# A change to a kernel

A Trainium2 kernel in raw Bass. Each change is traced through the code before it is run; then its result is given, and at the end why.

## The inputs

From the reference program:

~~~python
D_MODEL = 2048
BATCH = 1
SEQ = 1024
DEPTH = 1
FOX_HEADS = 8
FOX_HEAD_DIM = 128
FOX_WIDTH = FOX_HEADS * FOX_HEAD_DIM
SWA_Q_HEADS = 16
SWA_KV_HEADS = 4
SWA_HEAD_DIM = 64
SWA_GROUP = SWA_Q_HEADS // SWA_KV_HEADS
SWA_WIDTH = SWA_Q_HEADS * SWA_HEAD_DIM
SWA_KV_WIDTH = SWA_KV_HEADS * SWA_HEAD_DIM
WINDOW = 128
Q_BLOCK = 128
LN_EPS = 1e-5
NEG_INF = -1e30
DEEPNORM_ALPHA = (2.0 * DEPTH) ** 0.25
DEEPNORM_BETA = (8.0 * DEPTH) ** -0.25
_SPLIT_SIZES = (FOX_WIDTH, FOX_WIDTH, FOX_WIDTH, FOX_HEADS,
                SWA_WIDTH, SWA_KV_WIDTH, SWA_KV_WIDTH,
                FOX_WIDTH, SWA_WIDTH,
                D_MODEL, D_MODEL)
IN_WIDTH = sum(_SPLIT_SIZES)
SPLIT_IDX = tuple(int(v) for v in np.cumsum(_SPLIT_SIZES)[:-1])
kernel_name = "hybrid_fox_swa_gated_deepnorm_adaln"
_drawn_inputs = setup_inputs
def setup_inputs(seed: int = 0) -> dict:
    key = jax.random.key(seed)
    ks = jax.random.split(key, 13)
    f32 = jnp.float32
    nrm = lambda k, shape, s: jax.random.normal(k, shape, f32) * s
    x = nrm(ks[0], (BATCH, SEQ, D_MODEL), 1.0)
    c = nrm(ks[1], (BATCH, D_MODEL), 1.0)
    w_ada = nrm(ks[2], (DEPTH, D_MODEL, 3 * D_MODEL), 0.5 * D_MODEL ** -0.5)
    b_ada = nrm(ks[3], (DEPTH, 3 * D_MODEL), 0.02)
    w_in = nrm(ks[4], (DEPTH, D_MODEL, IN_WIDTH), D_MODEL ** -0.5)
    b_f = jnp.linspace(2.0, 7.0, FOX_HEADS, dtype=f32)[None, :] + nrm(ks[5], (DEPTH, FOX_HEADS), 0.1)
    attn_sinks = nrm(ks[6], (DEPTH, SWA_Q_HEADS), 1.0)
    w_br_fox = nrm(ks[7], (DEPTH, FOX_WIDTH, D_MODEL), DEEPNORM_BETA * FOX_WIDTH ** -0.5)
    w_br_swa = nrm(ks[8], (DEPTH, SWA_WIDTH, D_MODEL), DEEPNORM_BETA * SWA_WIDTH ** -0.5)
    w_out = nrm(ks[9], (DEPTH, D_MODEL, D_MODEL), DEEPNORM_BETA * D_MODEL ** -0.5)
    ln_g = 1.0 + nrm(ks[10], (DEPTH, D_MODEL), 0.02)
    ln_b = nrm(ks[11], (DEPTH, D_MODEL), 0.02)
    return {"x": x, "c": c, "w_ada": w_ada, "b_ada": b_ada, "w_in": w_in, "b_f": b_f,
            "attn_sinks": attn_sinks, "w_br_fox": w_br_fox, "w_br_swa": w_br_swa,
            "w_out": w_out, "ln_g": ln_g, "ln_b": ln_b}
def setup_inputs(seed=0):
    import zlib
    import numpy as np
    out = dict(_drawn_inputs(seed))
    spreads = {}
    factors = {'b_ada': 8.0, 'b_f': 29.96, 'attn_sinks': 24.304, 'ln_g': 8.201, 'ln_b': 8.327}
    for name, (base, spread) in spreads.items():
        noise = np.random.default_rng([zlib.crc32(name.encode()), seed]).standard_normal(out[name].shape)
        drawn = base * np.exp(spread * noise) if base else spread * noise
        out[name] = __import__('jax').numpy.asarray(drawn.astype(out[name].dtype))
    for name, factor in factors.items():
        out[name] = (out[name] * factor).astype(out[name].dtype)
    return out
~~~

## The kernel

This version passes the check below. Parts that the changes do not touch are left out, as marked.

~~~python
from contextlib import ExitStack
import concourse.bass as bass
from concourse import mybir
F32 = mybir.dt.float32
F32R = mybir.dt.float32r
ALU = mybir.AluOpType
ACT = mybir.ActivationFunctionType
AX = mybir.AxisListType
ds = bass.ds
P = 128
D = 2048
SEQ = 1024
HALF = 512
KD = D // P
FOX_HEADS = 8
FOX_WIDTH = 1024
# ... lines 17 to 19 left out
SWA_WIDTH = 1024
LN_EPS = 1e-5
NEG = -1e30
FAR = 1e34
ALPHA = 2.0 ** 0.25
COL_FLOG = 3 * FOX_WIDTH
# ... lines 26 to 31 left out
B_FV = B_FK + FOX_WIDTH // P
B_G = B_FV + FOX_WIDTH // P
B_M = B_G + (FOX_WIDTH + SWA_WIDTH) // P
BLOCKS = B_M + 2 * D // P
ADA_DVE = 6
MMS = 48
TAIL = 2 * BLOCKS
class Steps:
    def __init__(self, eng, sem):
        self.eng, self.sem, self.total, self.base, self.n = eng, sem, 0, 0, 0
    def enter(self, before=0):
        self.base, self.n = self.total + before, 0
    def leave(self, steps, times=1, per=None):
        assert self.n == (steps // times if per is None else per), (self.n, steps, times)
        self.total += steps
# ... lines 47 to 50 left out
def build(nc, x, c, w_ada, b_ada, w_in, b_f, attn_sinks, w_br_fox, w_br_swa, w_out, ln_g, ln_b, out):
    x2 = x.rearrange("a (t p) d -> p (a t) d", p=P)
    out2 = out.rearrange("a (t p) d -> p (a t) d", p=P)
    ada_v = w_ada.rearrange("a (p k) n -> p (a k) n", p=P)
    w_in_v = w_in.rearrange("a (k p) n -> p (a k) n", p=P)
    wbf_v = w_br_fox.rearrange("a (k p) n -> p (a k) n", p=P)
    wbs_v = w_br_swa.rearrange("a (k p) n -> p (a k) n", p=P)
    w_out_v = w_out.rearrange("a (k p) n -> p (a k) n", p=P)
    proj_d = nc.dram_tensor("proj_scratch", (BLOCKS, P, SEQ), F32).ap()
    o_d = nc.dram_tensor("o_scratch", (KD, P, SEQ), F32).ap()
# ... lines 61 to 64 left out
    with ctx:
        def sem(name):
            return ctx.enter_context(nc.semaphore(name))
        def psum(name, shape):
            return ctx.enter_context(nc.psum_tensor(name, shape, F32))
        def sb(name, shape, dt=F32, scope=ctx):
            return scope.enter_context(nc.sbuf_tensor(name, shape, dt))
        w_raw = sb("w_raw", [P, 2, 1024])
        w_hi = sb("w_hi", [P, 2, 1024], F32R)
        w_lo = sb("w_lo", [P, 2, 1024], F32R)
        chunk_loaded = [sem("chunk_loaded_0"), sem("chunk_loaded_1")]
        chunk_hi = sem("chunk_hi")
        chunk_lo = sem("chunk_lo")
        chunk_used = sem("chunk_used")
        dve_step = sem("dve_step")
        act_step = sem("act_step")
        def load_chunk(sp, n, slot, source, first=False):
            if not first:
                sp.wait_ge(chunk_lo, n - 1)
            dst = w_raw[:, slot, :].rearrange("p (k n) -> p k n", k=source.shape[1])
            sp.dma_start(dst, source).then_inc(chunk_loaded[slot], 16)
        def split_hi(act, n, slot, loads):
            act.wait_ge(chunk_loaded[slot], 16 * loads)
            if not (isinstance(n, int) and n < 2):
                act.wait_ge(chunk_used, n - 1)
            nc.scalar.copy(w_hi[:, slot, :], w_raw[:, slot, :]).then_inc(chunk_hi, 1)
        def split_lo(dve, n, slot):
            dve.wait_ge(chunk_hi, n + 1)
            nc.vector.tensor_tensor(w_lo[:, slot, :], w_raw[:, slot, :], w_hi[:, slot, :].bitcast(F32),
                                    ALU.subtract).then_inc(chunk_lo, 1)
        main = ExitStack()
        with main:
            psums = ExitStack()
            main.enter_context(psums)
            def pst(name, shape):
                return psums.enter_context(nc.psum_tensor(name, shape, F32))
# ... lines 101 to 193 left out
            ada_read = sem("ada_read")
# ... lines 195 to 256 left out
            def _(sp):
                def load_ada(j, slot):
                    for s in range(2):
                        sp.dma_start(ada_raw[:, slot, :, s, :],
                                     ada_v[:, :, ds(s * D + j * P, P)]).then_inc(ada_loaded[slot], 16)
                sp.dma_start(x_t[:, 0, :], x2[:, 0, :]).then_inc(x_loaded[0], 16)
                sp.dma_start(c_sb[:, 0:KD], c.rearrange("a (p k) -> p (a k)", p=P)).then_inc(c_loaded, 16)
                sp.dma_start(ada_rows[:], b_ada[0, 0:2 * D].rearrange("(r p) -> r p", p=P)).then_inc(c_loaded, 16)
# ... lines 265 to 267 left out
                with sp.Fori(1, 4) as g:
                    for t in range(2):
                        sp.wait_ge(ada_done, 2 * g + (t - 1))
                        load_ada(2 * g + t, t)
# ... lines 272 to 285 stand in the diff
                    sp.wait_ge(proj_stored[s], 16)
                sp.dma_start(fg[0][:], proj_d[0, 0:FOX_HEADS, :]).then_inc(fg_loaded, 16)
                sp.dma_start(bf_c[:], b_f.rearrange("a h -> h a"), allow_slow_non_contiguous=True).then_inc(fg_loaded, 16)
# ... lines 289 to 303 left out
                with sp.Fori(0, 2) as g:
                    with sp.Fori(0, 4) as m:
                        for par in range(2):
# ... lines 307 to 312 left out
                            t0 = (2 * m + par) * P
# ... lines 314 to 341 left out
            def _(pool):
# ... lines 343 to 348 left out
                for q in range(4):
                    own(nc.gpsimd.affine_select(out=head_sel[:], in_=head_sel[:], compare_op=ALU.not_equal, fill=1.0,
                                                base=-32 * q, pattern=[[-1, FOX_HEADS]], channel_multiplier=1))
# ... lines 352 to 373 left out
                own(nc.gpsimd.affine_select(out=dist[:, 1, :], in_=dist[:, 1, :], compare_op=ALU.is_ge, fill=FAR,
                                            base=0, pattern=[[-1, P]], channel_multiplier=1))
                nc.gpsimd.affine_select(out=dist[:, 0, :], in_=dist[:, 0, :], compare_op=ALU.is_gt, fill=FAR,
                                        base=0, pattern=[[1, P]], channel_multiplier=-1).then_inc(consts, 1)
# ... lines 378 to 390 left out
            def _(act):
                def ada_row_out(j, slot, first=False):
                    act.wait_ge(ada_done, j + 1)
                    if not first:
                        act.wait_ge(ada_turned, j - 1)
                    nc.scalar.copy(ada_row[:, slot, :], (adaP if slot else oP)[0:1, 0:2 * P]
                                   ).then_inc(ada_row_ready, 1)
# ... lines 398 to 406 left out
                def modulate(j):
                    act.wait_ge(ada_read, j + 1)
                    nc.scalar.activation(xnT[:, ds(j, 1), :], xnT[:, ds(j, 1), :], ACT.Identity,
                                         bias=ada_s[:, ds(j, 1), 0:1].rearrange("p a s -> p (a s)"),
                                         scale=ada_s[:, ds(j, 1), 1:2].rearrange("p a s -> p (a s)")
                                         ).then_inc(mod_ready, 1)
                    act.wait_ge(mod_ready, j + 1)
                    nc.scalar.copy(h_hi[:, ds(j, 1), :], xnT[:, ds(j, 1), :]).then_inc(h_hi_ready, 1)
                for slot in range(2):
                    x_step(slot, slot, first=True)
# ... lines 417 to 432 stand in the diff
                    if half == 0:
                        act.wait_ge(half0_done, b + 1)
                    else:
                        act.wait_ge(chunk_used, 2 * b + 2)
                    if not isinstance(b, int):
                        act.wait_ge(proj_stored[half], 16 * b)
                    nc.scalar.copy(stage[:, half, :], projP[:, half, :]).then_inc(proj_copied, 1)
                    act.wait_ge(proj_copied, 2 * b + (half + 1))
# ... lines 441 to 451 stand in the diff
                act.wait_ge(fg_neg, 1)
                nc.scalar.activation(fg[2][:], fg[1][:], ACT.Exp).then_inc(fg_exp, 1)
# ... lines 454 to 456 left out
                nc.scalar.activation(cum_k[0:FOX_HEADS, :], fg[4][:], ACT.Copy, scale=-1.0).then_inc(cum_hi, 1)
                nc.scalar.copy(cum_q[64:64 + FOX_HEADS, :], fg[4][:]).then_inc(cum_hi, 1)
# ... lines 459 to 497 left out
                with act.Fori(0, FOX_HEADS) as h:
                    def q_high(i):
                        act.wait_ge(f_q_loaded[i % 2], 64 * h + 16 * (i // 2 + 1))
                        act.wait_ge(f_qk, 8 * h + i)
                        nc.scalar.activation(fq_hi[:], fq_raw[:, i % 2, :], ACT.Copy,
                                             scale=float(P) ** -0.5).then_inc(f_q_hi, 1)
# ... lines 504 to 512 left out
                    for i in range(8):
# ... lines 514 to 517 left out
                        nc.scalar.activation(fp_w[:, 0:i + 1, :].rearrange("p j t -> p (j t)"),
                                             sP[:, :, :].rearrange("p a t -> p (a t)")[:, 0:(i + 1) * P], ACT.Exp,
                                             bias=neg_max[:, 0:1], accum_out=row_sum[:, 0:1]).then_inc(f_exp, 1)
# ... lines 521 to 543 left out
            def _(dve):
# ... lines 545 to 591 left out
                def h_low(j):
                    dve.wait_ge(h_hi_ready, j + 1)
                    nc.vector.tensor_tensor(h_lo[:, ds(j, 1), :], xnT[:, ds(j, 1), :],
                                            h_hi[:, ds(j, 1), :].bitcast(F32), ALU.subtract).then_inc(h_ready, 1)
                XS = 6 + ADA_DVE - 1
                own.enter()
                for slot in range(2):
                    x_step(slot, slot, 1, first=True)
                own.leave(2 * XS)
                with dve.Fori(0, 3) as g:
                    own.enter(2 * XS * g)
# ... lines 603 to 608 stand in the diff
                    for slot in range(2):
                        j = 2 * g + (slot + 8)
# ... lines 611 to 621 left out
                own.leave(2 * AS)
                for j in range(KD - 2, KD):
                    ada_take(j, j % 2)
# ... lines 625 to 633 stand in the diff
                z, a, e, t, acc = [f[:] for f in fg]
                dve.wait_ge(fg_loaded, 32)
                dve.wait_ge(consts, 1)
                own.enter()
                own(nc.vector.tensor_scalar(z, z, bf_c[:, 0:1], None, ALU.add))
# ... lines 639 to 782 left out
            def _(pe):
# ... lines 784 to 828 left out
                        x_turn(2 * g + slot, slot)
                with pe.Fori(4, KD // 2) as g:
# ... lines 831 to 836 stand in the diff
                        if n == 0:
                            pe.wait_ge(chunk_lo, 2 * b + (e + 1))
                        if n % 24 == 0 and e == 0 and not isinstance(b, int):
                            pe.wait_ge(proj_copied, 2 * b + (half - 1))
                        if isinstance(b, int) and half == 0 and part == 0:
# ... lines 842 to 864 left out
                with pe.Fori(0, 2) as g:
                    with pe.Fori(0, 4) as m:
                        for par in range(2):
                            u = 8 * g + 2 * m + par
                            b = u + B_G
                            def scores(e):
# ... lines 871 to 874 left out
                                for i in range(4):
                                    dst = sP[:, i // 2, 2 * P * (i % 2):2 * P * (i % 2 + 1)]
# ... lines 877 to 914 left out
                with pe.Fori(0, FOX_HEADS) as h:
# ... lines 916 to 922 left out
                    for i in range(8):
                        b = 4 * h + (B_M + i // 2)
                        e = i % 2
                        first = 18 if i == 0 else 0
# ... lines 927 to 932 left out
                        for a in range(i // 4 + 1):
                            c0, c1 = a * HALF, min((a + 1) * HALF, (i + 1) * P)
                            dst = sP[:, a, 0:c1 - c0]
# ... lines 936 to 954 left out
                        for j in range(i + 1):
                            for part, (v, w) in enumerate(((fv_hi, fpT_hi), (fv_hi, fpT_lo), (fv_lo, fpT_hi))):
                                last = nc.tensor.matmul(oP[:, 0:P], v[:, j, :], w[:, j, :],
                                                        start=(j == 0 and part == 0), stop=(j == i and part == 2))
                        last.then_inc(f_pv, 1)
# ... lines 960 to 986 stand in the diff
            og_g = sem("og_g")
            og_hi_ready = sem("og_hi_ready")
            og_ready = sem("og_ready")
            aux_loaded = sem("aux_loaded")
            sg_ready = sem("sg_ready")
            y_read = sem("y_read")
            t_ready = sem("t_ready")
            mg_hi_ready = sem("mg_hi_ready")
            mg_ready = sem("mg_ready")
            gate_loaded2 = sem("gate_slice_loaded")
            z_x = sem("z_x_loaded")
# ... lines 998 to 1003 stand in the diff
            ln_loaded = sem("ln_loaded")
            ln_done = sem("ln_done")
# ... lines 1006 to 1039 stand in the diff
                        sp.wait_ge(out_stored, 64)
                    for tb in range(4):
                        sp.dma_start(z[:, tb, :], x2[:, 4 * H + tb, :]).then_inc(z_x, 16)
                    with sp.Fori(0, 4) as cg:
# ... lines 1044 to 1049 stand in the diff
                                             ).then_inc(gate_loaded2, 16)
                            if H == 0 and kk % 2 == 1:
                                k = 4 * cg + kk // 2
                                sp.wait_ge(sg_ready, KD)
                                sp.wait_ge(og_ready, k + KD)
# ... lines 1055 to 1067 stand in the diff
                        for tb in range(4):
                            nc.gpsimd.tensor_scalar(z[:, tb, cols], z[:, tb, cols], z_mv[:, tb, 0:1],
                                                    z_sm[:, 3, tb:tb + 1], ALU.subtract, ALU.mult
                                                    ).then_inc(pool_step2, 1)
                        pool.wait_ge(ln_loaded, 32 * cs + (128 * H + 32))
                        for tb in range(4):
                            pool.wait_ge(pool_step2, 8 * cs + (32 * H + 1 + tb))
                            nc.gpsimd.tensor_tensor(z[:, tb, cols], z[:, tb, cols], lng[:], ALU.mult
                                                    ).then_inc(pool_step2, 1)
                        for tb in range(4):
                            pool.wait_ge(pool_step2, 8 * cs + (32 * H + 5 + tb))
                            nc.gpsimd.tensor_tensor(z[:, tb, cols], z[:, tb, cols], lnb[:], ALU.add
# ... lines 1080 to 1112 stand in the diff
                            if not (last and kk == 7):
                                split_hi(act, c + 1, (kk + 1) % 2, 4 * cg + (TAIL // 2 + 32 * H + 17 + (kk + 1) // 2))
                            if H == 0 and kk % 2 == 1:
                                k = 4 * cg + kk // 2
                                act.wait_ge(aux_loaded, 32 * k + (32 * KD + 32))
                                nc.scalar.activation(sg[:, 0, :], aux[:, 1, :], ACT.Sigmoid).then_inc(sg_ready, 1)
                                act.wait_ge(og_t, k + (KD + 1))
                                nc.scalar.copy(og_hi[:, ds(k, 1), :].rearrange("p a t -> p (a t)"), aux[:, 0, :]
                                               ).then_inc(og_hi_ready, 1)
                    with act.Fori(0, 4 - H) as cg:
# ... lines 1123 to 1175 stand in the diff
                                    og_hi[:, ds(k, 1), :].bitcast(F32).rearrange("p a t -> p (a t)"),
                                    ALU.subtract).then_inc(og_ready, 1)
                        cols = ds(cg * HALF, HALF)
                        dve.wait_ge(gate_loaded2, 16 * cg + (64 * H + 16))
                        dve.wait_ge(z_x, 64 * (H + 1))
                        for tb in range(4):
                            if tb < 3:
# ... lines 1183 to 1240 stand in the diff
                                    pe.wait_ge(z_read, 4 * cg + (16 * H + tb + 1))
                                for k2 in range(2):
                                    for part, (m, w) in enumerate(((mg_hi, w_hi), (mg_hi, w_lo), (mg_lo, w_hi))):
                                        last = nc.tensor.matmul(
                                            zP[:, tb, :], m[:, 2 * kk + k2, tb * P:(tb + 1) * P],
# ... lines 1246 to 1267 left out
~~~

## The check

Each version is built for the chip and then run in the instruction-level simulator with its race detector on. The run must end, and the outputs must be finite and agree with the reference within bounds. A version can fail by a data race, a semaphore race, a deadlock, NaN or inf, wrong values, a read of memory that it has not written, or a refusal by the build. The simulator fills memory that was never written with NaN and refuses most reads of bytes that still belong to an earlier tile.

## Change 1, to the kernel above

~~~diff
--- before.py
+++ after.py
@@ -272,14 +272,14 @@
                         sp.wait_ge(x_turned, 4 * (2 * g + (t - 1)))
                         sp.dma_start(x_t[:, t, :], x2[:, ds(2 * g + t, 1), :]
                                      .rearrange("p a d -> p (a d)")).then_inc(x_loaded[t], 16)
+                def block_in(b, col, first=False):
+                    for kh in range(2):
+                        load_chunk(sp, 2 * b + kh, kh, w_in_v[:, 8 * kh:8 * kh + 8, ds(col, P)], first)
+                block_in(0, COL_FLOG, first=True)
                 with sp.Fori(4, KD // 2) as g:
                     for t in range(2):
                         sp.wait_ge(ada_done, 2 * g + (t - 1))
                         load_ada(2 * g + t, t)
-                def block_in(b, col, first=False):
-                    for kh in range(2):
-                        load_chunk(sp, 2 * b + kh, kh, w_in_v[:, 8 * kh:8 * kh + 8, ds(col, P)], first)
-                block_in(0, COL_FLOG, first=True)
                 with sp.Fori(B_SQ, B_FQ) as b:
                     block_in(b, COL_REST + P * (b - 1))
                 for s in range(2):
@@ -417,16 +417,18 @@
                 with act.Fori(1, 4) as g:
                     for slot in range(2):
                         x_step(2 * g + slot, slot)
+                for e in range(2):
+                    split_hi(act, e, e, 1)
                 act.wait_ge(xt_copied, 32)
                 with act.Fori(4, 7) as g:
                     for slot in range(2):
                         j = 2 * g + slot
-                        ada_row_out(j, slot)
                         modulate(2 * (j - 8))
                         modulate(2 * (j - 8) + 1)
+                        ada_row_out(j, slot)
                 for slot in range(2):
+                    modulate(KD - 4 + slot)
                     ada_row_out(KD - 2 + slot, slot)
-                    modulate(KD - 4 + slot)
                 modulate(KD - 2)
                 modulate(KD - 1)
                 def copy_proj(b, half):
@@ -441,11 +443,11 @@
                     dst = proj_d[ds(b, 1), :, half * HALF:(half + 1) * HALF].rearrange("a p t -> p (a t)")
                     act.dma_start(dst, stage[:, half, :]).then_inc(proj_stored[half], 16)
                 def proj_step(b):
-                    split_hi(act, 2 * b + 1, 1, b + 1)
+                    if not isinstance(b, int):
+                        split_hi(act, 2 * b + 1, 1, b + 1)
                     split_hi(act, 2 * b + 2, 0, b + 2)
                     copy_proj(b, 0)
                     copy_proj(b, 1)
-                split_hi(act, 0, 0, 1)
                 proj_step(0)
                 with act.Fori(B_SQ, B_FQ) as b:
                     proj_step(b)
@@ -603,6 +605,8 @@
                     for slot in range(2):
                         x_step(2 * g + (slot + 2), slot, g + 2)
                 own.leave(6 * XS, 3)
+                for e in range(2):
+                    split_lo(dve, e, e)
                 AS = ADA_DVE - 1
                 with dve.Fori(0, 3) as g:
                     own.enter(2 * AS * g)
@@ -625,9 +629,9 @@
                 for j in range(KD - 2, KD):
                     h_low(j)
                 def proj_step(b):
-                    split_lo(dve, 2 * b + 1, 1)
+                    if not isinstance(b, int):
+                        split_lo(dve, 2 * b + 1, 1)
                     split_lo(dve, 2 * b + 2, 0)
-                split_lo(dve, 0, 0)
                 proj_step(0)
                 with dve.Fori(B_SQ, B_FQ) as b:
                     proj_step(b)
@@ -831,6 +835,7 @@
                     for slot in range(2):
                         ada_chunk(2 * g + slot, slot, g + 1)
                 ada_turn(KD - 1, 1)
+                pe.wait_ge(ada_read, KD)
                 def proj(b, e, lo=0, hi=MMS):
                     for n in range(lo, hi):
                         half, k, part = n // 24, n // 3 % 8, n % 3
@@ -960,27 +965,29 @@
         with ExitStack() as last_part:
             def sb2(name, shape, dt=F32):
                 return sb(name, shape, dt, last_part)
-            yP = last_part.enter_context(nc.psum_tensor("yP", [P, 2, HALF], F32))
+            yP = last_part.enter_context(nc.psum_tensor("yP", [P, 4, HALF], F32))
             zP = last_part.enter_context(nc.psum_tensor("zP", [P, 4, HALF], F32))
+            with ExitStack() as late:
+                lng_all = sb("lng_all", [P, D], F32, late)
+                lnb_all = sb("lnb_all", [P, D], F32, late)
             og_hi = sb2("og_hi", [P, KD, HALF], F32R)
             og_lo = sb2("og_lo", [P, KD, HALF], F32R)
             with ExitStack() as early:
+                g_in = sb("g_in", [P, KD, HALF], F32, early)
                 o_in = sb("o_in", [P, KD, HALF], F32, early)
-                early_pad = sb("early_pad", [P, KD, HALF], F32, early)
-                g_in = sb("g_in", [P, KD, HALF], F32, early)
             mg_hi = sb2("mg_hi", [P, KD, HALF], F32R)
             mg_lo = sb2("mg_lo", [P, KD, HALF], F32R)
             z = sb2("z", [P, 4, D])
             aux = sb2("aux", [P, 2, HALF])
             sg = sb2("sg", [P, 2, HALF])
-            ta = sb2("ta", [P, HALF])
-            tb_ = sb2("tb", [P, HALF])
+            z_tmp = sb2("z_tmp", [P, 4, HALF])
+            ta, tb_ = z_tmp[:, 0, :], z_tmp[:, 1, :]
             gate_sl = sb2("gate_sl", [P, HALF])
             lng = sb2("lng", [P, HALF])
             lnb = sb2("lnb", [P, HALF])
             z_bn = sb2("z_bn", [P, 4, 4, 6])
             z_mv = sb2("z_mv", [P, 4, 2])
-            z_sm = sb2("z_sm", [P, 4, 4])
+            z_sm = sb2("z_sm", [P, 6, 4])
             og_in = [sem(f"og_in_{q}") for q in range(4)]
             og_sig = sem("og_sig")
             og_t = sem("og_t")
@@ -998,6 +1005,7 @@
             z_done = sem("z_product_done")
             z_read = sem("z_read")
             z_added = sem("z_added")
+            z_summed = sem("z_summed")
             z_var = sem("z_var")
             z_std = sem("z_std")
             ln_ready = sem("ln_ready")
@@ -1006,34 +1014,40 @@
             out_stored = sem("out_stored")
             dve_step2 = sem("dve_step2")
             pool_step2 = sem("pool_step2")
+            ln_all_loaded = sem("ln_all_loaded")
+            z_normed = sem("z_normed")
+            ln_part = sem("ln_part")
+            dve_out = sem("dve_out")
+            pool_out = sem("pool_out")
+            last_stored = sem("last_stored")
             block = last_part.enter_context(nc.Block())
-            def chunk_of(H, n):
-                return n + (TAIL + 64 * H)
+            DVE_COLS = 1408
             @block.sync
             def _(sp):
+                def aux_in(nb, H):
+                    for w in range(2):
+                        sp.dma_start(aux[:, w, :], proj_d[ds(nb + (B_M + KD * w), 1), :, H * HALF:(H + 1) * HALF]
+                                     .rearrange("a p t -> p (a t)")).then_inc(aux_loaded, 16)
+                load_chunk(sp, TAIL + 1, 1, wbf_v[:, :, P:2 * P])
                 for q in range(4):
-                    for src, base, dst in ((o_d, 0, o_in), (proj_d, B_G, g_in)):
+                    for src, base, dst in ((proj_d, B_G, g_in), (o_d, 0, o_in)):
                         sp.dma_start(dst[:, 4 * q:4 * q + 4, :],
                                      src[base + 4 * q:base + 4 * q + 4, :, 0:HALF].rearrange("k p t -> p k t")
                                      ).then_inc(og_in[q], 16)
+                    if q == 1:
+                        load_chunk(sp, TAIL + 2, 0, wbs_v[:, :, 0:P])
+                aux_in(0, 0)
+                load_chunk(sp, TAIL + 3, 1, wbs_v[:, :, P:2 * P])
+                sp.wait_ge(sg_ready, 1)
+                aux_in(1, 0)
                 for H in range(2):
-                    t0 = H * HALF
-                    def branch_in(nb, first=False):
-                        if not first:
-                            load_chunk(sp, 2 * nb + (TAIL + 64 * H), 0, wbf_v[:, :, ds(nb * P, P)])
+                    if H == 1:
+                        sp.wait_ge(og_ready, 2 * KD)
+                    with sp.Fori(2 - 2 * H, KD) as nb:
+                        load_chunk(sp, 2 * nb + (TAIL + 64 * H), 0, wbf_v[:, :, ds(nb * P, P)])
                         load_chunk(sp, 2 * nb + (TAIL + 64 * H + 1), 1, wbs_v[:, :, ds(nb * P, P)])
-                        if H == 0 and not first:
-                            sp.wait_ge(sg_ready, nb)
-                        if H == 1:
-                            sp.wait_ge(og_ready, 2 * KD)
-                            sp.wait_ge(sg_ready, nb + 2 * KD)
-                        for w in range(2):
-                            sp.dma_start(aux[:, w, :], proj_d[ds(nb + (B_M + KD * w), 1), :, t0:t0 + HALF]
-                                         .rearrange("a p t -> p (a t)")).then_inc(aux_loaded, 16)
-                    if H == 0:
-                        branch_in(0, first=True)
-                    with sp.Fori(1 - H, KD) as nb:
-                        branch_in(nb)
+                        sp.wait_ge(sg_ready, nb + 2 * KD * H)
+                        aux_in(nb, H)
                     if H == 0:
                         sp.wait_ge(og_ready, KD)
                     else:
@@ -1044,6 +1058,12 @@
                         for kk in range(8):
                             load_chunk(sp, 8 * cg + (TAIL + 64 * H + 32 + kk), kk % 2,
                                        w_out_v[:, 2 * kk:2 * kk + 2, ds(cg * HALF, HALF)])
+                            if kk == 5 and H == 1:
+                                sp.wait_ge(chunk_used, TAIL + 96)
+                                for src, dst in ((ln_g, lng_all), (ln_b, lnb_all)):
+                                    sp.dma_start(dst[:, ds(cg * HALF, HALF)],
+                                                 src[0:1, ds(cg * HALF, HALF)].broadcast_to([P, HALF])
+                                                 ).then_inc(ln_all_loaded, 16)
                             if kk == 3:
                                 sp.wait_ge(z_read, 4 * cg + (16 * H + 4))
                                 sp.dma_start(gate_sl[:], gate_d[0:1, ds(cg * HALF, HALF)].broadcast_to([P, HALF])
@@ -1055,13 +1075,23 @@
                                 for w, src, base in ((0, o_d, 0), (1, proj_d, B_G)):
                                     sp.dma_start(aux[:, w, :], src[ds(k + base, 1), :, HALF:SEQ]
                                                  .rearrange("a p t -> p (a t)")).then_inc(aux_loaded, 16)
+                for tb in range(4):
+                    for done, cols in ((dve_out, slice(0, DVE_COLS)), (pool_out, slice(DVE_COLS, D))):
+                        sp.wait_ge(done, tb + 1)
+                        sp.dma_start(out2[:, 4 + tb, cols], z[:, tb, cols]).then_inc(last_stored, 16)
+                sp.wait_ge(last_stored, 128)
             @block.gpsimd
             def _(pool):
-                for H in range(2):
+                for k in range(KD):
+                    pool.wait_ge(og_sig, k + 1)
+                    nc.gpsimd.tensor_tensor(g_in[:, k, :], g_in[:, k, :], z_tmp[:, k % 2, :], ALU.mult
+                                            ).then_inc(og_g, 1)
+                for H in range(1):
                     pool.wait_ge(ln_ready, H + 1)
                     for cs in range(4):
                         n = 4 * cs + 16 * H
-                        pool.wait_ge(ln_done, n)
+                        if n:
+                            pool.wait_ge(ln_done, n)
                         cols = slice(cs * HALF, (cs + 1) * HALF)
                         pool.dma_start(lng[:], ln_g[0:1, cols].broadcast_to([P, HALF])).then_inc(ln_loaded, 16)
                         pool.dma_start(lnb[:], ln_b[0:1, cols].broadcast_to([P, HALF])).then_inc(ln_loaded, 16)
@@ -1080,33 +1110,67 @@
                                                     ).then_inc(ln_done, 1)
                         pool.wait_ge(ln_done, n + 4)
                         pool.dma_start(out2[:, 4 * H:4 * H + 4, cols], z[:, :, cols]).then_inc(out_stored, 16)
-                pool.wait_ge(out_stored, 128)
-            def loads_of(H, n):
-                return n // 2 + (TAIL // 2 + 32 * H + 1)
+                pool.wait_ge(ln_all_loaded, 128)
+                for tb in range(4):
+                    cols = slice(DVE_COLS, D)
+                    pool.wait_ge(z_normed, tb + 1)
+                    nc.gpsimd.tensor_tensor(z[:, tb, cols], z[:, tb, cols], lng_all[:, cols], ALU.mult
+                                            ).then_inc(pool_step2, 1)
+                    pool.wait_ge(pool_step2, 33 + tb)
+                    nc.gpsimd.tensor_tensor(z[:, tb, cols], z[:, tb, cols], lnb_all[:, cols], ALU.add
+                                            ).then_inc(pool_out, 1)
+                pool.wait_ge(out_stored, 64)
             @block.scalar
             def _(act):
+                def root_and_back(H):
+                    act.wait_ge(z_var, H + 1)
+                    nc.scalar.activation(z_sm[:, 1, :], z_sm[:, 0, :], ACT.Sqrt).then_inc(z_std, 1)
+                    if H == 0:
+                        nc.scalar.activation(z_sm[:, 5, :], z_sm[:, 0, :], ACT.Sigmoid)
+                def og_high(k):
+                    act.wait_ge(og_t, k + 1)
+                    nc.scalar.copy(og_hi[:, k, :], o_in[:, k, :]).then_inc(og_hi_ready, 1)
+                def merge_gates(nb, H):
+                    act.wait_ge(aux_loaded, 32 * nb + (1024 * H + 32))
+                    nc.scalar.activation(sg[:], aux[:], ACT.Sigmoid).then_inc(sg_ready, 1)
+                def merged_high(nb, H):
+                    act.wait_ge(t_ready, nb + (KD * H + 1))
+                    nc.scalar.copy(mg_hi[:, ds(nb, 1), :].rearrange("p a t -> p (a t)"), ta
+                                   ).then_inc(mg_hi_ready, 1)
+                split_hi(act, TAIL + 1, 1, TAIL // 2 + 1)
                 for q in range(4):
                     act.wait_ge(og_in[q], 32)
                     for r in range(4):
                         k = 4 * q + r
                         if k >= 2:
-                            act.wait_ge(og_t, k - 1)
-                        nc.scalar.activation(sg[:, k % 2, :], g_in[:, k, :], ACT.Sigmoid).then_inc(og_sig, 1)
-                        if k >= 1:
-                            act.wait_ge(og_t, k)
-                            nc.scalar.copy(og_hi[:, k - 1, :], o_in[:, k - 1, :]).then_inc(og_hi_ready, 1)
-                act.wait_ge(og_t, KD)
-                nc.scalar.copy(og_hi[:, KD - 1, :], o_in[:, KD - 1, :]).then_inc(og_hi_ready, 1)
+                            act.wait_ge(og_g, k - 1)
+                        nc.scalar.activation(z_tmp[:, k % 2, :], g_in[:, k, :], ACT.Sigmoid).then_inc(og_sig, 1)
+                        if k >= 2:
+                            og_high(k - 2)
+                        if k == 11:
+                            split_hi(act, TAIL + 2, 0, TAIL // 2 + 2)
+                        if k == 13:
+                            split_hi(act, TAIL + 3, 1, TAIL // 2 + 2)
+                            merge_gates(0, 0)
+                og_high(KD - 2)
+                og_high(KD - 1)
+                split_hi(act, TAIL + 4, 0, TAIL // 2 + 3)
+                merged_high(0, 0)
+                merge_gates(1, 0)
+                merged_high(1, 0)
                 for H in range(2):
-                    with act.Fori(0, KD) as nb:
+                    def branch_step(nb):
                         c0 = 2 * nb + (TAIL + 64 * H)
                         split_hi(act, c0 + 1, 1, nb + (TAIL // 2 + 32 * H + 1))
-                        act.wait_ge(aux_loaded, 32 * nb + (1024 * H + 32))
-                        nc.scalar.activation(sg[:], aux[:], ACT.Sigmoid).then_inc(sg_ready, 1)
+                        if H == 1 and isinstance(nb, int):
+                            root_and_back(0)
+                        merge_gates(nb, H)
                         split_hi(act, c0 + 2, 0, nb + (TAIL // 2 + 32 * H + 2))
-                        act.wait_ge(t_ready, nb + (KD * H + 1))
-                        nc.scalar.copy(mg_hi[:, ds(nb, 1), :].rearrange("p a t -> p (a t)"), ta[:]
-                                       ).then_inc(mg_hi_ready, 1)
+                        merged_high(nb, H)
+                    if H == 1:
+                        branch_step(0)
+                    with act.Fori(2 - H, KD) as nb:
+                        branch_step(nb)
                     def out_step(cg, last):
                         for kk in range(8):
                             c = 8 * cg + (TAIL + 64 * H + 32 + kk)
@@ -1123,53 +1187,105 @@
                         out_step(cg, False)
                     if H == 1:
                         out_step(3, True)
-                    act.wait_ge(z_var, H + 1)
-                    nc.scalar.activation(z_sm[:, 1, :], z_sm[:, 0, :], ACT.Sqrt).then_inc(z_std, 1)
+                root_and_back(1)
+                act.wait_ge(ln_ready, 2)
+                for tb in range(4):
+                    cols = slice(DVE_COLS, D)
+                    nc.scalar.activation(z[:, tb, cols], z[:, tb, cols], ACT.Identity, bias=z_sm[:, 4, tb:tb + 1],
+                                         scale=z_sm[:, 3, tb:tb + 1]).then_inc(z_normed, 1)
             @block.vector
             def _(dve):
                 own = Steps(dve, dve_step2)
-                own.enter()
-                for k in range(KD + 1):
-                    if k < KD:
-                        dve.wait_ge(og_in[k // 4], 32)
-                        dve.wait_ge(og_sig, k + 1)
-                        own(nc.vector.tensor_tensor(g_in[:, k, :], g_in[:, k, :], sg[:, k % 2, :], ALU.mult))
-                        nc.vector.tensor_tensor(o_in[:, k, :], o_in[:, k, :], g_in[:, k, :], ALU.mult
-                                                ).then_inc(og_t, 1)
-                    if k >= 1:
-                        dve.wait_ge(og_hi_ready, k)
-                        nc.vector.tensor_tensor(og_lo[:, k - 1, :], o_in[:, k - 1, :],
-                                                og_hi[:, k - 1, :].bitcast(F32), ALU.subtract).then_inc(og_ready, 1)
-                own.leave(KD)
+                def og_low(k):
+                    dve.wait_ge(og_hi_ready, k + 1)
+                    nc.vector.tensor_tensor(og_lo[:, k, :], o_in[:, k, :], og_hi[:, k, :].bitcast(F32),
+                                            ALU.subtract).then_inc(og_ready, 1)
+                def y_weigh(nb, H, br, bank):
+                    c0 = 2 * nb + (TAIL + 64 * H)
+                    dve.wait_ge(sg_ready, nb + (2 * KD * H + 1))
+                    if br == 0 and not (isinstance(nb, int) and nb == 0 and H == 0):
+                        dve.wait_ge(mg_ready, nb + KD * H)
+                    dve.wait_ge(chunk_used, c0 + (br + 1))
+                    nc.vector.tensor_tensor((ta, tb_)[br], yP[:, 2 * bank + br, :], sg[:, br, :], ALU.mult
+                                            ).then_inc(y_read, 1)
+                def merge(nb, H):
+                    dve.wait_ge(y_read, 2 * nb + (2 * KD * H + 2))
+                    nc.vector.tensor_tensor(ta, ta, tb_, ALU.add).then_inc(t_ready, 1)
+                    dve.wait_ge(mg_hi_ready, nb + (KD * H + 1))
+                    nc.vector.tensor_tensor(mg_lo[:, ds(nb, 1), :].rearrange("p a t -> p (a t)"), ta,
+                                            mg_hi[:, ds(nb, 1), :].bitcast(F32).rearrange("p a t -> p (a t)"),
+                                            ALU.subtract).then_inc(mg_ready, 1)
+                split_lo(dve, TAIL + 1, 1)
+                for k in range(KD):
+                    dve.wait_ge(og_in[k // 4], 32)
+                    dve.wait_ge(og_g, k + 1)
+                    nc.vector.tensor_tensor(o_in[:, k, :], o_in[:, k, :], g_in[:, k, :], ALU.mult).then_inc(og_t, 1)
+                    if k >= 2:
+                        og_low(k - 2)
+                    if k == 11:
+                        split_lo(dve, TAIL + 2, 0)
+                    if k == 13:
+                        split_lo(dve, TAIL + 3, 1)
+                og_low(KD - 2)
+                og_low(KD - 1)
+                y_weigh(0, 0, 0, 0)
+                split_lo(dve, TAIL + 4, 0)
+                y_weigh(0, 0, 1, 0)
+                merge(0, 0)
+                y_weigh(1, 0, 0, 1)
+                y_weigh(1, 0, 1, 1)
+                merge(1, 0)
+                def z_rest(cg, H, tbs):
+                    for tb in tbs:
+                        nc.vector.bn_stats(z_bn[:, tb, ds(cg, 1), :].rearrange("p a s -> p (a s)"),
+                                           z[:, tb, ds(cg * HALF, HALF)]).then_inc(z_added, 1)
+                def norm_scalars(H):
+                    dve.wait_ge(z_added, 16 * (H + 1))
+                    for tb in range(4):
+                        last = nc.vector.bn_aggr(z_mv[:, tb, :], z_bn[:, tb, :, :].rearrange("p c s -> p (c s)"))
+                    own(last)
+                    nc.vector.tensor_scalar(z_sm[:, 0, :], z_mv[:, :, 1], LN_EPS, None, ALU.add).then_inc(z_var, 1)
+                    dve.wait_ge(z_std, H + 1)
+                    r, w = z_sm[:, 2, :], z_sm[:, 3, :]
+                    own(nc.vector.reciprocal(r, z_sm[:, 1, :]))
+                    own(nc.vector.tensor_tensor(w, r, r, ALU.mult))
+                    own(nc.vector.tensor_tensor(w, w, z_sm[:, 0, :], ALU.mult))
+                    own(nc.vector.tensor_scalar(w, w, -0.5, 1.5, ALU.mult, ALU.add))
+                    own(nc.vector.tensor_tensor(w, w, r, ALU.mult))
+                    nc.vector.scalar_tensor_tensor(out=z_sm[:, 4, :], in0=w, scalar=-1.0, in1=z_mv[:, :, 0],
+                                                   op0=ALU.mult, op1=ALU.mult).then_inc(ln_ready, 1)
                 for H in range(2):
-                    with dve.Fori(0, KD) as nb:
+                    def branch_step(nb, bank):
                         c0 = 2 * nb + (TAIL + 64 * H)
                         split_lo(dve, c0 + 1, 1)
-                        dve.wait_ge(sg_ready, nb + (32 * H + 1))
-                        dve.wait_ge(mg_ready, nb + KD * H)
-                        dve.wait_ge(chunk_used, c0 + 1)
-                        nc.vector.tensor_tensor(ta[:], yP[:, 0, :], sg[:, 0, :], ALU.mult).then_inc(y_read, 1)
+                        if H == 1 and isinstance(nb, int) and nb == 0:
+                            own.enter()
+                            z_rest(3, 0, range(4))
+                            norm_scalars(0)
+                            own.leave(6)
+                        y_weigh(nb, H, 0, bank)
                         split_lo(dve, c0 + 2, 0)
-                        dve.wait_ge(chunk_used, c0 + 2)
-                        nc.vector.tensor_tensor(tb_[:], yP[:, 1, :], sg[:, 1, :], ALU.mult).then_inc(y_read, 1)
-                        dve.wait_ge(y_read, 2 * nb + (2 * KD * H + 3))
-                        nc.vector.tensor_tensor(ta[:], ta[:], tb_[:], ALU.add).then_inc(t_ready, 1)
-                        dve.wait_ge(mg_hi_ready, nb + (KD * H + 1))
-                        nc.vector.tensor_tensor(mg_lo[:, ds(nb, 1), :].rearrange("p a t -> p (a t)"), ta[:],
-                                                mg_hi[:, ds(nb, 1), :].bitcast(F32).rearrange("p a t -> p (a t)"),
-                                                ALU.subtract).then_inc(mg_ready, 1)
-                    def out_step(cg, last):
-                        own.enter(4 * cg)
+                        y_weigh(nb, H, 1, bank)
+                        merge(nb, H)
+                    if H == 1:
+                        branch_step(0, 0)
+                        branch_step(1, 1)
+                    with dve.Fori(1, KD // 2) as pair:
+                        for bank in range(2):
+                            branch_step(2 * pair + bank, bank)
+                    def out_step(cg, last=False):
                         for kk in range(8):
                             c = 8 * cg + (TAIL + 64 * H + 32 + kk)
                             if not (last and kk == 7):
                                 split_lo(dve, c + 1, (kk + 1) % 2)
+                            if kk == 1 and not (isinstance(cg, int) and cg == 0):
+                                z_rest(cg - 1, H, range(4))
                             if H == 0 and kk % 2 == 1:
                                 k = 4 * cg + kk // 2
                                 dve.wait_ge(sg_ready, k + (KD + 1))
-                                nc.vector.tensor_tensor(tb_[:], aux[:, 1, :], sg[:, 0, :], ALU.mult).then_inc(og_g, 1)
-                                dve.wait_ge(og_g, k + 1)
-                                nc.vector.tensor_tensor(aux[:, 0, :], aux[:, 0, :], tb_[:], ALU.mult).then_inc(og_t, 1)
+                                nc.vector.tensor_tensor(tb_, aux[:, 1, :], sg[:, 0, :], ALU.mult).then_inc(og_g, 1)
+                                dve.wait_ge(og_g, k + (KD + 1))
+                                nc.vector.tensor_tensor(aux[:, 0, :], aux[:, 0, :], tb_, ALU.mult).then_inc(og_t, 1)
                                 dve.wait_ge(og_hi_ready, k + (KD + 1))
                                 nc.vector.tensor_tensor(
                                     og_lo[:, ds(k, 1), :].rearrange("p a t -> p (a t)"), aux[:, 0, :],
@@ -1183,58 +1299,71 @@
                                 dve.wait_ge(z_done, 3 * cg + (12 * H + tb + 1))
                             else:
                                 dve.wait_ge(chunk_used, 8 * cg + (TAIL + 64 * H + 40))
-                            tmp = (ta, tb_)[tb % 2]
-                            nc.vector.tensor_tensor(tmp[:], zP[:, tb, :], gate_sl[:], ALU.mult).then_inc(z_read, 1)
+                            nc.vector.tensor_tensor(z_tmp[:, tb, :], zP[:, tb, :], gate_sl[:], ALU.mult
+                                                    ).then_inc(z_read, 1)
                             dve.wait_ge(z_read, 4 * cg + (16 * H + 5 + tb))
-                            own(nc.vector.scalar_tensor_tensor(out=z[:, tb, cols], in0=z[:, tb, cols], scalar=ALPHA,
-                                                               in1=tmp[:], op0=ALU.mult, op1=ALU.add))
-                            nc.vector.bn_stats(z_bn[:, tb, ds(cg, 1), :].rearrange("p a s -> p (a s)"),
-                                               z[:, tb, cols]).then_inc(z_added, 1)
-                    with dve.Fori(0, 4 - H) as cg:
-                        out_step(cg, False)
+                            nc.vector.scalar_tensor_tensor(out=z[:, tb, cols], in0=z[:, tb, cols], scalar=ALPHA,
+                                                           in1=z_tmp[:, tb, :], op0=ALU.mult, op1=ALU.add
+                                                           ).then_inc(z_summed, 1)
+                        dve.wait_ge(z_summed, 4 * cg + (16 * H + 4))
+                    out_step(0)
+                    with dve.Fori(1, 4 - H) as cg:
+                        out_step(cg)
                     if H == 1:
-                        out_step(3, True)
-                    own.leave(16, per=4)
-                    dve.wait_ge(z_added, 16 * (H + 1))
-                    own.enter()
-                    for tb in range(4):
-                        last = nc.vector.bn_aggr(z_mv[:, tb, :], z_bn[:, tb, :, :].rearrange("p c s -> p (c s)"))
-                    own(last)
-                    nc.vector.tensor_scalar(z_sm[:, 0, :], z_mv[:, :, 1], LN_EPS, None, ALU.add).then_inc(z_var, 1)
-                    dve.wait_ge(z_std, H + 1)
-                    r, w = z_sm[:, 2, :], z_sm[:, 3, :]
-                    own(nc.vector.reciprocal(r, z_sm[:, 1, :]))
-                    own(nc.vector.tensor_tensor(w, r, r, ALU.mult))
-                    own(nc.vector.tensor_tensor(w, w, z_sm[:, 0, :], ALU.mult))
-                    own(nc.vector.tensor_scalar(w, w, -0.5, 1.5, ALU.mult, ALU.add))
-                    nc.vector.tensor_tensor(w, w, r, ALU.mult).then_inc(ln_ready, 1)
-                    own.leave(5, per=5)
+                        out_step(3, last=True)
+                own.enter()
+                z_rest(3, 1, range(4))
+                norm_scalars(1)
+                own.leave(6)
+                dve.wait_ge(ln_ready, 2)
+                dve.wait_ge(ln_all_loaded, 128)
+                cols = slice(0, DVE_COLS)
+                for tb in range(4):
+                    nc.vector.scalar_tensor_tensor(out=z[:, tb, cols], in0=z[:, tb, cols], scalar=z_mv[:, tb, 0:1],
+                                                   in1=lng_all[:, cols], op0=ALU.subtract, op1=ALU.mult
+                                                   ).then_inc(ln_part, 1)
+                    dve.wait_ge(ln_part, tb + 1)
+                    nc.vector.scalar_tensor_tensor(out=z[:, tb, cols], in0=z[:, tb, cols],
+                                                   scalar=z_sm[:, 3, tb:tb + 1], in1=lnb_all[:, cols],
+                                                   op0=ALU.mult, op1=ALU.add).then_inc(dve_out, 1)
             @block.tensor
             def _(pe):
-                pe.sem_inc(y_read, 1)
                 pe.sem_inc(z_read, 4)
-                def branch(H, nb, first=False):
+                def y_product(br, bank, slot, k):
+                    for part, (w, o) in enumerate(((w_hi, og_hi), (w_hi, og_lo), (w_lo, og_hi))):
+                        last = nc.tensor.matmul(yP[:, 2 * bank + br, :], w[:, slot, k * P:(k + 1) * P],
+                                                o[:, 8 * br + k, :],
+                                                start=(k == 0 and part == 0), stop=(k == 7 and part == 2))
+                    return last
+                for br in range(2):
+                    for n in range(12):
+                        for nb in range(2):
+                            k = n - 4 * nb
+                            if 0 <= k < 8:
+                                if k == 0:
+                                    pe.wait_ge(chunk_lo, TAIL + 1 + 2 * br + nb)
+                                if nb == 0:
+                                    pe.wait_ge(og_ready, 8 * br + k + 1)
+                                last = y_product(br, nb, nb, k)
+                                if k == 7:
+                                    last.then_inc(chunk_used, 1)
+                def branch(H, nb, bank):
                     for br in range(2):
                         pe.wait_ge(chunk_lo, 2 * nb + (TAIL + 64 * H + 1 + br))
-                        pe.wait_ge(y_read, 2 * nb + (2 * KD * H + br))
+                        pe.wait_ge(y_read, 2 * nb + (2 * KD * H - 3 + br))
                         for k in range(8):
-                            if first:
-                                pe.wait_ge(og_ready, 8 * br + k + 1)
-                            for part, (w, o) in enumerate(((w_hi, og_hi), (w_hi, og_lo), (w_lo, og_hi))):
-                                last = nc.tensor.matmul(yP[:, br, :], w[:, br, k * P:(k + 1) * P], o[:, 8 * br + k, :],
-                                                        start=(k == 0 and part == 0), stop=(k == 7 and part == 2))
+                            last = y_product(br, bank, br, k)
                         last.then_inc(chunk_used, 1)
                 for H in range(2):
-                    if H == 0:
-                        branch(0, 0, first=True)
-                    else:
+                    if H == 1:
                         pe.wait_ge(og_ready, 2 * KD)
-                    with pe.Fori(1 - H, KD) as nb:
-                        branch(H, nb)
-                    pe.wait_ge(mg_ready, KD * (H + 1))
+                    with pe.Fori(1 - H, KD // 2) as pair:
+                        for bank in range(2):
+                            branch(H, 2 * pair + bank, bank)
                     with pe.Fori(0, 4) as cg:
                         for kk in range(8):
                             c = 8 * cg + (TAIL + 64 * H + 32 + kk)
+                            pe.wait_ge(mg_ready, KD * H + 2 * kk + 2)
                             pe.wait_ge(chunk_lo, c + 1)
                             for tb in range(4):
                                 if kk == 0:
~~~

### Trace

1. The hunks in order.
 - SP, main: `block_in(0, COL_FLOG, first=True)` moves ahead of the last ada loads (w_raw slots 0 and 1, chunk_loaded).
 - ACT, main: chunks 0 and 1 are split before `xt_copied`; `modulate` moves ahead of `ada_row_out`.
 - DVE, main: `split_lo` of chunks 0 and 1 is hoisted. PE gains `pe.wait_ge(ada_read, KD)`.
 - Allocation: yP grows from 2 to 4 banks; `late` (lng_all, lnb_all) and `early` (g_in, o_in) overlay later tensors; z_tmp replaces ta and tb; z_sm becomes [P,6,4].
 - New semaphores: z_summed, ln_all_loaded, z_normed, ln_part, dve_out, pool_out, last_stored.
 - SP tail: chunks TAIL+1 to TAIL+3 are loaded explicitly; the `og_ready` wait for H=1 moves ahead of the branch loop; the ln loads and last stores move to SP.
 - Pool: takes the g_in product (og_g) and the tail columns of the last normalisation.
 - ACT and DVE: a two-block prologue, banked branches, deferred bn_stats, a split last normalisation.
 - PE: an interleaved prologue, two yP banks, a per-kk mg_ready wait.

2. Main part: can the hoisted splits stall? `load_chunk` with first=True has no wait, and SP issues it after the x loads. ACT's `split_hi(act, e, e, 1)` has int n<2 and so skips chunk_used. DVE waits chunk_hi 1 and 2, both from ACT. Neither side depends on ada. Modulate 0 to 11 run for j=8..13, then 12 and 13, each behind its own `ada_read` wait; `modulate(2*(j-8)+1)` needs ada_read at most 12 at j=13, and the ada rows through j-1 have been turned out by then. No cycle appears in the printed lines.

3. Space. Bytes per partition: w_raw, w_hi and w_lo 24576; og_hi and og_lo 65536; mg_hi and mg_lo 65536; z 32768; aux 4096; sg 4096; z_tmp 8192; gate_sl, lng and lnb 6144; small tensors 384+32+96=512. The sum is 211456. The Trainium skill's SBUF page gives about 208 KiB usable, so about 1,400 bytes remain. Any tensor kept in ctx from lines left out would count too; that is not visible. PSUM: 4+4 banks fill all eight; whether ctx holds another bank is also not visible.

4. Overlays. g_in lies under mg_hi and o_in under mg_lo. The first mg_hi write, `merged_high(0, 0)`, comes after ACT's `og_high(KD - 1)`, which waits og_t 16, so Pool and DVE have finished with g_in. The first mg_lo write follows DVE's wait for og_hi_ready 16, and DVE's own o_in reads reach it back through og_ready, PE and chunk_used. lng_all and lnb_all occupy 16 KiB of og_hi; their loads wait `chunk_used` TAIL+96, the end of the H=1 branch products. Closed.

5. Prologue counts. PE finishes wbf block 0 (TAIL+1), wbf block 1 (TAIL+2), wbs block 0 (TAIL+3), wbs block 1 (TAIL+4). `y_weigh(0, 0, 1, 0)` waits only `chunk_used` c0+2 = TAIL+2, yet its data is complete at TAIL+3. Is it early? Before it DVE runs `split_lo(dve, TAIL + 4, 0)`, which waits chunk_hi TAIL+5; ACT gives that only after `act.wait_ge(chunk_used, n - 1)` = TAIL+3. The order holds. `y_weigh(1, 0, 0, 1)` waits TAIL+3 (needs TAIL+2) and `y_weigh(1, 0, 1, 1)` waits TAIL+4. Closed.

6. The z_tmp slots: ACT at k waits og_g k-1, so Pool has read slot k%2 of k-2. At k=11 ACT's `split_hi(TAIL + 2)` needs chunk_used TAIL+1, which needs og_ready 8, produced by DVE at k=9 from og_high(7) at ACT k=9. At k=13 chunk_used TAIL+2 again needs only og_ready 8. There is no cycle.

7. Banked branches. For block nb PE waits y_read `2 * nb + (2 * KD * H - 3 + br)`. The former user of the bank is nb-2, whose increment is 2(nb-2)+br+1 = 2nb-3+br. For nb=2 that is 1 and 2; for nb=15, 27 and 28; for H=1, nb=0, 29 and 30, which are block 14 of H=0. These agree.

8. SP's H=1 entry. The removed code loaded chunks 2nb+TAIL+64 and the next one first, then waited `sp.wait_ge(og_ready, 2 * KD)`. The new code has
 `if H == 1: sp.wait_ge(og_ready, 2 * KD)`
 ahead of the `sp.Fori` that holds `load_chunk(sp, 2 * nb + (TAIL + 64 * H), 0, ...)`. So chunk TAIL+64 is issued only after og_ready reaches 32. Does anyone need that chunk in order to reach 32?

9. og_ready supply. The prologue gives 16. The other 16 come from DVE in the H=0 `out_step`, at odd kk, with k = 4*cg + kk//2. Increment 17 comes at cg=0, kk=1; a middle one, cg=2, kk=1, is k=8, the 25th. The 32nd is k=15, at cg=3, kk=7.

10. DVE at H=0, cg=3, kk=7: c = 24+TAIL+32+7 = TAIL+63. `if not (last and kk == 7)` has last=False, because `dve.Fori(1, 4 - H)` runs cg 1 to 3 with the default. So `split_lo(dve, c + 1, (kk + 1) % 2)`, chunk TAIL+64, comes first and waits chunk_hi TAIL+65. The k=15 block, with its `og_ready` increment, stands after it. At that point og_ready is 31.

11. ACT at the same place: `split_hi(act, c + 1, (kk + 1) % 2, 4 * cg + (TAIL // 2 + 32 * H + 17 + (kk + 1) // 2))` asks for 12+TAIL/2+17+4 = TAIL/2+33 loads of slot 0. Even chunks 0 to TAIL+64 number TAIL/2+33, so the wait requires the load of TAIL+64 itself. ACT's copy of og_hi for k=15 also follows this split.

12. Could another line load TAIL+64? SP's H=0 out loop loads `8 * cg + (TAIL + 64 * H + 32 + kk)`, at most TAIL+63. The loads ahead of the loops are TAIL+1 to TAIL+3, and the H=0 branch loop ends at TAIL+31. No other engine loads chunks in the tail. The cycle is: SP waits og_ready 32; DVE waits chunk_hi TAIL+65 before giving it; ACT waits for the load SP has not issued. The order is fixed on each queue, so no timing avoids it.

13. Remaining places, briefly. og_g at H=0 is awaited as k+KD+1 after Pool's 16, which fits. The last stores wait dve_out and pool_out separately, and ln_all_loaded 128 equals four cg times two loads of 16. They lie beyond the stall.

14. Weighing. The overlays, the chunk_used orders and the yP banks close. Space is tight but fits on the printed sum, with unseen allocations the only doubt. The moved og_ready wait closes a cycle on every schedule, at the end of the first half. The forecast is a deadlock.

Verdict before the run: it deadlocks (chance of passing: 3 in 100).

### Result

The version deadlocked.

~~~text
DeadlockException: Deadlock detected!
simulate(): machine quiescent with 6 timeline(s) still parked — deadlock:
  Core 0: DVE waits for ACT, ACT waits for SP, SP waits for DVE.
  The program has branches, so an instruction said to be still to come may never run.
  Core 0: DVE is stuck at I-5851 (TensorTensor, kernel.py:93): chunk_hi (Sem102) is 234 and must be >= 235. ACT I-5177 (TensorCopy, kernel.py:90) adds 1 on each pass of its loop, and ACT is stuck in that loop at I-5278; 26 more instructions would add to it.
  Core 0: ACT is stuck at I-5278 (RegisterAlu, just before kernel.py:90): chunk_loaded_0 (Sem100) is 1872 and must be >= 1888. SP I-4737 (DMACopy, kernel.py:85) would add 16, but comes 4 instructions after I-4724, where SP is stuck; 4 more instructions would add to it.
  Core 0: SP is stuck at I-4724 (RegisterMove, just after kernel.py:1076): og_ready (Sem197) is 31 and must be >= 32. DVE I-5783 (TensorTensor, kernel.py:1290) adds 1 on each pass of its loop, and DVE is stuck in that loop at I-5851; 3 more instructions would add to it.
  Core 0: PL is stuck at I-4908 (DMACopy, kernel.py:1096): ln_ready (Sem212) is 0 and must be >= 1. DVE I-5961 (TensorScalarPtr, kernel.py:1255) would add 1, but comes 45 instructions after I-5851, where DVE is stuck; 1 more instruction would add to it.
  Core 0: PE is stuck at I-6851 (RegisterMove, just after kernel.py:1373): og_ready (Sem197) is 31 and must be >= 32. DVE I-5783 (TensorTensor, kernel.py:1290) adds 1 on each pass of its loop, and DVE is stuck in that loop at I-5851; 3 more instructions would add to it.
~~~

## Trying a fix

Steps 8 to 12 found it. The stuck values fit chunk TAIL+64: DVE wants chunk_hi 235, ACT chunk_loaded_0 1888, SP og_ready 32 against 31. The repair must let both first chunk loads precede SP's wait, yet keep it before aux_in, which overwrites what og_ready protects.

~~~diff
--- before.py
+++ after.py
@@ -1042,9 +1042,9 @@
                 aux_in(1, 0)
                 for H in range(2):
-                    if H == 1:
-                        sp.wait_ge(og_ready, 2 * KD)
                     with sp.Fori(2 - 2 * H, KD) as nb:
                         load_chunk(sp, 2 * nb + (TAIL + 64 * H), 0, wbf_v[:, :, ds(nb * P, P)])
                         load_chunk(sp, 2 * nb + (TAIL + 64 * H + 1), 1, wbs_v[:, :, ds(nb * P, P)])
+                        if H == 1:
+                            sp.wait_ge(og_ready, 2 * KD)
                         sp.wait_ge(sg_ready, nb + 2 * KD * H)
                         aux_in(nb, H)
~~~

The load of TAIL+65 needs only chunk_lo TAIL+64, which DVE gives before its stall, so both loads go out, the split ends and og_ready reaches 32. The aux buffer stays guarded on every pass. No count or space changes. The second half has not run yet, so its deferred statistics, overlays and split stores could hide another fault; their printed counts agree, which makes a pass likely. Chance of passing: 85 in 100.

The patched version passed the check.

The patched version passed, in the simulator and not on a chip; the stall is gone and no second fault shows. The patch cures the fault: the wait stands where the removed code had it, and the prefetch is kept. After the first pass it is already met. "must let both first chunk loads precede SP's wait" asks too much: the 32nd increment needs the load of TAIL+64, not that of TAIL+65.

## Why change 1 failed

A wait may stand ahead of a load only if the increment that meets it does not need that load. The rule follows from the fixed order of each engine's queue. Before the change, SP issued both chunk loads of the block first and waited only ahead of the `aux` loads, so the prefetch could go out.

A chip would hang too: the Trainium skill's hang page names unsatisfiable semaphore waits as a cause. Not run on a chip.

The trace in hindsight. The forecast was right, and steps 8 to 12 decided it. Three remarks are loose: step 2 says "Neither side depends on ada", but SP issues the first chunk loads behind the `ada_done` waits of its `sp.Fori(1, 4)`, so both splits do depend on the early ada steps, though without a cycle; step 1 has the ln loads move to SP, but Pool keeps those of H=0, and the `og_g` wait of step 13 comes before the stall (DVE passed it for k=0 to 14), so its "beyond the stall" fits only the last stores and `ln_all_loaded`.

The failing run already settled the doubt in step 3: the build accepted the space, since the simulation ran. It also showed that the main part and the prologue ran through, so steps 2, 5 and 6 hold as to stalls. Step 2's claim about `ada_read` rested on left-out lines. The last-normalisation counts of step 13 were first reached by the patched version, whose pass bears them out. The trace named no second fault, and none appeared.

To carry over. When a wait moves ahead of a prefetch, find the increment that meets it, and check whether that increment needs the prefetch, directly or through other engines, above all at the last trip of a loop that prepares the next phase's chunk.
